# A change to a kernel

A Trainium2 kernel in Tile. Each change is traced through the code before it is run; then its result is given, and at the end why.

## The inputs

From the reference program:

~~~python
D_MODEL = 1024
BATCH = 1
SEQ = 1024
DEPTH = 1
HEAD_DIM = 64
NA_HEADS = 8
NA_WIDTH = NA_HEADS * HEAD_DIM
NA_KH = 8
NA_KW = 16
GRID_W = 64
SWA_Q_HEADS = 8
SWA_KV_HEADS = 2
SWA_WIDTH = SWA_Q_HEADS * HEAD_DIM
SWA_KV_WIDTH = SWA_KV_HEADS * HEAD_DIM
SWA_WINDOW = 128
SWA_BLOCK = 128
ROPE_THETA = 10000.0
MIX_WIDTH = NA_WIDTH + SWA_WIDTH
LN_EPS = 1e-5
MASK_VALUE = -1e30
SECTION_WIDTHS = (NA_WIDTH, NA_WIDTH, NA_WIDTH, NA_WIDTH, SWA_WIDTH, SWA_KV_WIDTH, SWA_KV_WIDTH, SWA_WIDTH)
IN_WIDTH = sum(SECTION_WIDTHS)
SPLIT_POINTS = tuple(sum(SECTION_WIDTHS[:i + 1]) for i in range(len(SECTION_WIDTHS) - 1))
DEEPNORM_ALPHA = (2.0 * DEPTH) ** 0.25
DEEPNORM_BETA = (8.0 * DEPTH) ** -0.25
kernel_name = "hymba_natten_swa_deepnorm_encoder"
_drawn_inputs = setup_inputs
def setup_inputs(seed: int = 0) -> dict:
    key = jax.random.key(seed)
    k_x, k_in, k_rpb, k_sink, k_out, k_g, k_b = jax.random.split(key, 7)
    x = jax.random.normal(k_x, (BATCH, SEQ, D_MODEL), jnp.float32)
    col_scale = jnp.concatenate([
        jnp.ones((2 * NA_WIDTH,), jnp.float32),
        jnp.full((NA_WIDTH,), DEEPNORM_BETA, jnp.float32),
        jnp.ones((NA_WIDTH + SWA_WIDTH + SWA_KV_WIDTH,), jnp.float32),
        jnp.full((SWA_KV_WIDTH,), DEEPNORM_BETA, jnp.float32),
        jnp.ones((SWA_WIDTH,), jnp.float32),
    ])
    w_in = jax.random.normal(k_in, (DEPTH, D_MODEL, IN_WIDTH), jnp.float32) * (D_MODEL ** -0.5) * col_scale
    rel_pos_bias = 0.02 * jax.random.normal(k_rpb, (DEPTH, NA_HEADS, 2 * NA_KH - 1, 2 * NA_KW - 1), jnp.float32)
    sink_logits = 0.5 * jax.random.normal(k_sink, (DEPTH, SWA_Q_HEADS), jnp.float32)
    w_out = jax.random.normal(k_out, (DEPTH, MIX_WIDTH, D_MODEL), jnp.float32) * (MIX_WIDTH ** -0.5) * DEEPNORM_BETA
    ln_gain = 1.0 + 0.02 * jax.random.normal(k_g, (DEPTH, D_MODEL), jnp.float32)
    ln_bias = 0.02 * jax.random.normal(k_b, (DEPTH, D_MODEL), jnp.float32)
    return {"x": x, "w_in": w_in, "rel_pos_bias": rel_pos_bias, "sink_logits": sink_logits,
            "w_out": w_out, "ln_gain": ln_gain, "ln_bias": ln_bias}
def setup_inputs(seed=0):
    import zlib
    import numpy as np
    out = dict(_drawn_inputs(seed))
    spreads = {}
    factors = {'rel_pos_bias': 64.0, 'sink_logits': 64.0, 'ln_gain': 7.316, 'ln_bias': 7.415}
    for name, (base, spread) in spreads.items():
        noise = np.random.default_rng([zlib.crc32(name.encode()), seed]).standard_normal(out[name].shape)
        drawn = base * np.exp(spread * noise) if base else spread * noise
        out[name] = __import__('jax').numpy.asarray(drawn.astype(out[name].dtype))
    for name, factor in factors.items():
        out[name] = (out[name] * factor).astype(out[name].dtype)
    return out
~~~

## The kernel

This version passes the check below. Parts that the changes do not touch are left out, as marked.

~~~python
from contextlib import ExitStack
import concourse.bass as bass
import concourse.tile as tile
from concourse import mybir
from concourse.masks import make_identity
F32 = mybir.dt.float32
F32R = mybir.dt.float32r
F16 = mybir.dt.float16
I32 = mybir.dt.int32
BF16 = mybir.dt.bfloat16
AF = mybir.ActivationFunctionType
ALU = mybir.AluOpType
S = 1024
D = 1024
HD = 64
GW = 64
ROWS = 16
KT = D // 128
ALPHA = 2.0 ** 0.25
EPS = 1e-5
NEG = -1e30
PSCALE = 2.0 ** 14
QSCALE = 2.0 ** -15
LTT, LPP, BP, BH, BR, ND, NA, NX, F1 = 1, 6, 2, 9, 5, 1, 1, 6, 0.2
NSPLIT, NP = 6, 2
ORDER = ["zb0", "z0", "zb1", "kb", "qb0", "z1", "qb1", "zb2", "qb2", "k0", "qb3", "zb3", "q0", "k1", "q1",
         "k2", "q2", "z2", "k3", "q3", "z3"]
NPRO = 6
NS = 21 - NPRO
ZPRO = (0, 1, 2, 5)
ZSUM = (1, 5, 11, 14)
NR = 8
FILL = ORDER[NPRO:]
FILL_AT = [0, 8, 17, 25, 33, 41, 49, 57, 66, 74, 81, 89, 97, 105, 112, 121, 123.5, 126, 128, 131, 136]
ZTAG = {"z3": "zv", "zb3": "zc", "z2": "zs", "zb1": "zd", "zb2": "ze"}
X1AT = 4
Z3_END = 119
WIN_AT = [186, 202, 218, 234]
VA_AT = [46, 49, 52, 55]
VA_STEP = [(0, 1, 1), (0, 1, 3), (1, 0, 1), (1, 0, 3)]
WO_TAG = ("wor", "wor", "raw", "raw") + ("wr",) * 5 + ("wor", "wor", "raw", "raw", "raw", "wr", "wr")
M_AT = [105, 112, 118, 120]
WO_PRE = (9, 10, 12, 13, 14, 15)
WO_MAX = 56
EO = (4, 5, 6, 7, 0, 1, 2, 3)
WO_AT = [67, 71, 75, 79, 128, 129, 130, 131]
WO_LD = [18, 22, 26, 30, 36, 39, 42, 45, 48, 112, 116, 33, 130, 130]
WIN0 = (0, 8, 24, 40)
WINW = (24, 32, 32, 24)
NROW = (11, 12)
NKEY = tuple(12 * w for w in WINW)
BOFF = (0, 23 * WINW[0], 23 * WINW[0], 23 * (WINW[0] + WINW[1]))
BTOT = 23 * (WINW[0] + WINW[1] + WINW[3])
ROPE_PERM = list(range(0, 16)) + list(range(32, 48)) + list(range(16, 32)) + list(range(48, 64))
SWAP = list(range(16, 32)) + list(range(0, 16))
def hybrid_block(ctx, tc, xT, x, wt, wv, wo, bias, sink, gain, lbias, cos, sin, bmask, out):
    nc = tc.nc
    PS = bass.MemoryType.PSUM
    const = ctx.enter_context(tc.tile_pool(name="const", bufs=1))
    big = ctx.enter_context(tc.tile_pool(name="big", bufs=8))
    wp = ctx.enter_context(tc.tile_pool(name="wp", bufs=3))
    zp = ctx.enter_context(tc.tile_pool(name="zp", bufs=1))
    dram = ctx.enter_context(tc.tile_pool(name="dram", bufs=1, space=bass.MemoryType.DRAM))
    ps2 = ctx.enter_context(tc.tile_pool(name="ps2", bufs=2, space=PS))
    ps1 = ctx.enter_context(tc.tile_pool(name="ps1", bufs=1, space=PS))
    def bank(tag):
        bufs = {"pj": 2, "s": 4, "t": 2}[tag]
        return (ps1 if bufs == 1 else ps2).tile([128, 512], F32, tag=tag, name=f"ps_{tag}", bufs=bufs)
    vd = dram.tile([4, S, 256], F16, name="vd")
    vwin = [dram.tile([4, ROWS, WINW[b] * 256], F16, name=f"vwin{b}") for b in range(4)]
    taken = [0]
    def big_tile(name, shape=(128, 2, 512), dt=F32R):
        n = taken[0]
        taken[0] += 1
        tag = "big" if n < 8 or 16 <= n < 24 or n >= 32 + NS else "big2"
        return big.tile(list(shape), dt, tag=tag, name=name)
    xh, xl, x16h, x16l = {}, {}, {}, {}
    for half in range(2):
# ... lines 79 to 82 left out
    def zslot(name, tag="z"):
        return zp.tile([128, S], F32, tag=tag, name=name, bufs=3 if tag == "z" else 1)
    identf = const.tile([128, 128], F32, name="identf")
    make_identity(nc, identf)
    vb = zp.tile([128, 8, 2, 2, HD], F16, tag="zv", name="vb", bufs=1)
    vsc = const.tile([128, 1], F32, name="vsc")
    vrs = const.tile([128, 1], F32, name="vrs")
    vscb = const.tile([128, 2], F32, name="vscb")
    invt = const.tile([128, 2], F32, name="invt")
    NT = len(ORDER)
    xsc = const.tile([128, 1], F32, name="xsc")
    xrs = const.tile([128, 1], F32, name="xrs")
    NW = NPRO + 1
    wm = const.tile([128, 2 * NPRO + NS], F32, name="wm")
    wg = const.tile([128, NW], F32, name="wg")
    wsc = const.tile([128, NW], F32, name="wsc")
    inv = const.tile([128, NW], F32, name="inv")
    sg = const.tile([128, 3], F32, name="sg")
    cs = const.tile([128, 2, 128], F32, name="cs")
    zc = const.tile([128, 4], F32, name="zc")
    zg = const.tile([128, 1], F32, name="zg")
    msc = const.tile([128, 1], F32, name="msc")
    zcol = const.tile([128, 3], F32, name="zcol")
    wom = const.tile([128, 16], F32, name="wom")
    wog = const.tile([128, 1], F32, name="wog")
    wos = const.tile([128, 1], F32, name="wos")
    oinv = const.tile([128, 1], F32, name="oinv")
    rsg = const.tile([128, 1], F32, name="rsg")
    junk = zp.tile([128, 2048], BF16, tag="ze", name="junk", bufs=1)
    ones = const.tile([128, 128], BF16, name="ones")
    bm = const.tile([128, 384], F32, name="bm")
    sk = const.tile([128, 8], F32, name="sk")
    nsk = const.tile([128, 8], F32, name="nsk")
    raws, parts, tiles = {}, {}, {}
    def stk(kind):
        if kind == "q":
            return tiles["kq"].tile([128, S], F16, tag="qs", name="qs", bufs=4)
        return tiles["kq"].tile([128, S], F16, tag="ks", name="ks", bufs=8)
    ENG = ("act", "dve", "pool", "sp")
    queues = {e: [] for e in ENG}
    clock = {"step": None}
    class Op:
        def __init__(self, eng, fn, deps, prio):
            self.eng, self.fn, self.deps, self.step = eng, fn, [d for d in deps if d is not None], None
            self.prio, self.born, self.lag = prio, clock["step"], 2 if eng == "sp" else 0
        def emit(self):
            self.fn()
            self.step = -1 if clock["step"] is None else clock["step"]
    def enq(eng, fn, *deps, prio=1, after=0):
        op = Op(eng, fn, deps, prio)
        if clock["step"] is not None:
            queues[eng].append(op)
        elif after:
            events.setdefault(ran[0] + after, []).append(op.emit)
        else:
            op.emit()
        return op
    ran, events = [0], {}
    def pop(eng, n, top=1):
        q = queues[eng]
        ready = [op for op in q if op.prio <= top and all(d.step is not None and d.step + d.lag < clock["step"] for d in op.deps)]
        for op in sorted(ready, key=lambda op: op.prio)[:n]:
            q.remove(op)
            op.emit()
    def need(*ops):
        for op in ops:
            if op.step is None:
                need(*op.deps)
                queues[op.eng].remove(op)
                op.emit()
    NH = 2 * len(ORDER)
    NL = NH - 2 * NR
    def w_load(m):
        if m < NL:
            raw = wp.tile([128, 4, 128], F32, tag="wr", name=f"wr{m}", bufs=5)
            nc.sync.dma_start(raw, wt[m // 2, m % 2])
            raws[m] = raw
    def w_split(m):
        if m >= NH:
            return
        def hi():
            h = wp.tile([128, 4, 128], F16, tag="wh", name=f"wh{m}", bufs=4)
            l = wp.tile([128, 4, 128], F16, tag="wl", name=f"wl{m}", bufs=4)
            parts[m] = (h, l)
            nc.scalar.activation(h, raws[m], AF.Copy, scale=scale)
        def lo():
            h, l = parts[m]
            raw = raws.pop(m)
            nc.gpsimd.tensor_scalar(raw, raw, scale, 1.0, op0=ALU.mult, op1=ALU.mult)
            nc.gpsimd.tensor_sub(l, raw, h)
        g = min(m // 2, NPRO)
        scale = wsc[:, g:g + 1]
        o = enq("act", hi, load_ops.get(("w", m)), prio=0.5)
        o = enq("pool", lo, o, prio=0.5)
        w_ops[m] = o
        if m + 5 < NL:
            load_ops["w", m + 5] = enq("sp", lambda: w_load(m + 5), o)
    w_ops, stk_ops, load_ops = {}, {}, {}
    def w_scan(m):
        if m // 2 in ZPRO:
            nc.vector.tensor_reduce(cs[:, m % 2, :], raws[m].rearrange("p k c -> p c k"), axis=mybir.AxisListType.X,
                                    op=ALU.add, apply_absolute_value=True)
            return
        nc.scalar.activation(junk[:, :512], raws[m].rearrange("p k c -> p (k c)"), AF.Abs, accum_out=wm[:, m:m + 1])
    def w_scale(n):
        g, v = wg[:, n:n + 1], inv[:, n:n + 1]
        c, m = (2 * n, 2) if n < NPRO else (2 * NPRO, NS)
        ps = bank("t")
        if n in ZPRO:
            m = 128
            for i in range(2):
                nc.tensor.matmul(ps[:, :m], ones, cs[:, i, :].bitcast(BF16)[:, 1::2], start=(i == 0), stop=(i == 1))
        else:
            nc.tensor.matmul(ps[:, :m], ones, wm.bitcast(BF16)[:, 2 * c + 1:2 * (c + m):2], start=True, stop=True)
        nc.vector.tensor_reduce(g, ps[:, :m], axis=mybir.AxisListType.X, op=ALU.max if n >= NPRO or n in ZPRO else ALU.add)
        nc.vector.tensor_scalar_max(g, g, 2.0 ** -30)
        nc.vector.tensor_scalar(v.bitcast(I32), g.bitcast(I32), 0x7F800000, None, op0=ALU.bitwise_and)
        nc.vector.tensor_scalar(wsc[:, n:n + 1].bitcast(I32), v.bitcast(I32), 0x7F800000, None, op0=ALU.bitwise_xor)
        nc.vector.tensor_scalar(v, v, xrs, 0.5, op0=ALU.mult, op1=ALU.mult)
        nk, nq = ORDER.index("kb"), ORDER.index("qb0")
        if n >= NPRO - 1:
            i = n - NPRO + 1
            nc.vector.tensor_scalar(vscb[:, i:i + 1], v, vsc, 0.5, op0=ALU.mult, op1=ALU.mult)
            nc.vector.tensor_scalar_mul(invt[:, i:i + 1], v, 0.5)
        if n == NPRO:
            for i, (a, b) in enumerate(((nk, nq), (nk, NPRO), (NPRO, NPRO))):
                nc.vector.tensor_scalar(sg[:, i:i + 1], inv[:, a:a + 1], inv[:, b:b + 1], -0.125 / QSCALE ** 2,
                                        op0=ALU.mult, op1=ALU.mult)
            nc.vector.reciprocal(rsg, sg[:, 2:3])
    stks = {}
    def own(kind, p, j):
        if (kind, p, j) not in stks:
            stks[kind, p, j] = stk(kind)
        return stks[kind, p, j]
    def split_hl(h, l, src, scaled, eng):
        def hi():
            if scaled:
                nc.scalar.activation(h(), src, AF.Copy, scale=QSCALE)
            else:
                nc.scalar.copy(h(), src)
        def lo():
            if scaled:
                nc.vector.scalar_tensor_tensor(l(), src, QSCALE, h(), op0=ALU.mult, op1=ALU.subtract)
            else:
                (nc.gpsimd if eng == "pool" else nc.vector).tensor_sub(l(), src, h())
        return hi, lo
    def split_q(p, half, src, dep=None):
        sl = slice(512 * half, 512 * half + 512)
        ops = []
        prio = 0 if dep is None else 1
        eng = "pool" if dep and clock["step"] is not None else "dve"
        for j in range(2):
            a, o = slice(64 * j, 64 * j + 64), slice(64 - 64 * j, 128 - 64 * j)
# ... lines 236 to 238 left out
            ops.append(enq(eng, lo, o1, prio=prio, after=32 if dep else 0))
            stk_ops.setdefault((p, j, half), []).append(ops[-1])
        return ops
    def split_k(p, half, src, dep=None):
        sl = slice(512 * half, 512 * half + 512)
        ops = []
        prio = 0 if dep is None else 1
        eng = "pool" if dep and clock["step"] is not None else "dve"
        for j in range(2):
            a, o = slice(64 * j, 64 * j + 64), slice(64 - 64 * j, 128 - 64 * j)
            hi, lo = split_hl(lambda j=j, a=a: own("kh", p, j)[a, sl], lambda j=j, a=a: own("kl", p, j)[a, sl],
                              src[a], dep is None, eng)
            def dup_(w, j=j, a=a, o=o):
                t = own(w, p, j)
                nc.gpsimd.tensor_copy(t[o, sl], t[a, sl])
# ... lines 254 to 260 left out
    def rope(ps, half):
        live = clock["step"] is not None
        sl = slice(512 * half, 512 * half + 512)
        eng, mul = ("pool", nc.gpsimd) if live else ("dve", nc.vector)
        raw = tiles["ap"].tile([128, 512], F32, tag="va", name="rp_raw", bufs=6)
        sw = tiles["ap"].tile([128, 512], F32, tag="va", name="rp_sw", bufs=6)
        o1 = enq("act", lambda: nc.scalar.activation(raw, ps, AF.Copy, scale=QSCALE), prio=0)
        o2 = enq("dve", lambda: nc.vector.stream_shuffle(sw, raw, SWAP), o1, after=2)
        o3 = enq(eng, lambda: mul.tensor_mul(raw, raw, tiles["cos"][:, sl]), o2, after=3)
        o4 = enq(eng, lambda: mul.tensor_mul(sw, sw, tiles["sin"][:, sl]), o2, after=3)
        o5 = enq(eng, lambda: mul.tensor_add(raw, raw, sw), o3, o4, after=4)
        return raw, o1, o5
    def evac(name, half, ps):
        sl = slice(512 * half, 512 * half + 512)
        kind = name.rstrip("0123")
        p = int(name[-1]) if name[-1].isdigit() else 0
        n = ORDER.index(name)
        if kind in ("kb", "qb"):
            raw, o1, o5 = rope(ps, half)
# ... lines 280 to 289 left out
        if half == 0:
            zt[e] = zslot(f"z{e}", ZTAG.get(name, "z"))
        if name in ORDER[:3]:
            nc.scalar.activation(zt[e][:, sl], ps, AF.Silu, scale=inv[:, n:n + 1])
            return []
        half_inv = invt[:, 0:1] if n < NPRO else invt[:, 1:2]
        o = enq("act", lambda: nc.scalar.activation(zt[e][:, sl], ps, AF.Tanh, scale=half_inv), prio=0)
        o2 = enq("dve", lambda: nc.vector.scalar_tensor_tensor(
            zt[e][:, sl], zt[e][:, sl], 1.0, ps, op0=ALU.add, op1=ALU.mult), o, prio=0)
        stk_ops.setdefault(name, []).append(o2)
        return [o2]
    def z_col(e):
        i = 0 if e in (4, 0, 5) else 1 if e == 1 else 2
        return zcol[:, i:i + 1]
    groups = []
    def new_group():
        if len(groups) >= 2:
            need(*groups[-2])
        return bank("pj")
    def project(name):
        n = ORDER.index(name)
        w_split(2 * n + 2)
        for half in range(2):
            ps = new_group()
            for k in range(KT):
                if k % 4 == 0:
                    need(w_ops[2 * n + k // 4])
                h, l = parts[2 * n + k // 4]
                if n + 2 < NPRO and half == 0 and k == 4:
                    w_scan(2 * n + 4)
                if n + 2 < NPRO and half == 1 and k == 0:
                    w_scan(2 * n + 5)
                if half == 0 and k == 4:
                    w_split(2 * n + 3)
                if n + 2 < NPRO and half == 1 and k == 6:
                    w_scale(n + 2)
                for i, (a, b) in enumerate(((h, x16h), (h, x16l), (l, x16h))):
                    mv = b[half, k]
                    if name[0] == "q" and name[1] != "b":
                        mv = mv.rearrange("p (r b c) -> p b r c", b=4, r=8)
                    nc.tensor.matmul(ps, a[:, k % 4, :], mv,
                                     start=(k == 0 and i == 0), stop=(k == KT - 1 and i == 2))
                    if not (k == KT - 1 and i == 2):
                        yield
            groups.append(evac(name, half, ps))
            yield
    fill = []
    def run_to(c):
        while ran[0] < c:
            pump(1)
            ran[0] += 1
            for fn in events.pop(ran[0], ()):
                fn()
    def pump(n):
        while n > 0 and fill:
            try:
                next(fill[0])
                n -= 1
            except StopIteration:
                fill.pop(0)
    WO_SEQ = [(e, a) for a in range(2) for e in EO[:4]] + [(e, a) for e in EO[4:] for a in range(2)]
    wo_raw = {}
    wo_junk = wp.tile([128, 512], BF16, name="wo_junk", bufs=1)
    def wo_scan(n):
        nc.scalar.activation(wo_junk, wo_raw[n], AF.Abs, accum_out=wom[:, n:n + 1])
    ordered = ExitStack()
    with ExitStack() as vctx:
        vp = vctx.enter_context(tc.tile_pool(name="vp", bufs=2))
        vw = vctx.enter_context(tc.tile_pool(name="vw", bufs=1))
        wvh, wvl = [], []
        warm = vp.tile([128, 128], F16, name="warm", bufs=1)
        nc.vector.memset(warm, 0.0)
        ps = bank("t")
        for _ in range(27):
            nc.tensor.matmul(ps[:, :128], warm, warm, start=True, stop=True)
        nc.vector.memset(ones, 2.0 ** -13)
        def load_x(half, k, cuts=(0, 512)):
            raw = vp.tile([128, 512], F32, tag="xr", name="xraw", bufs=4)
            for q, a, b in zip((nc.scalar, nc.sync) if len(cuts) == 3 else (nc.sync,), cuts, cuts[1:]):
                q.dma_start(raw[:, a:b], xT[half, k, :, a:b])
                yield
            for a, b in zip(cuts, cuts[1:]):
                (nc.scalar.copy if len(cuts) == 2 else nc.vector.tensor_copy)(xh[half, k][:, a:b], raw[:, a:b])
                yield
            for a, b in zip(cuts, cuts[1:]):
                nc.vector.tensor_sub(xl[half, k][:, a:b], raw[:, a:b], xh[half, k][:, a:b].bitcast(F32))
                yield
        def load_wv(k, cuts=(0, 640)):
            raw = vp.tile([128, 640], F32, tag="wvr", name="wvraw", bufs=3)
# ... lines 379 to 381 left out
            h = vw.tile([128, 640], F32R, name=f"wvh{k}")
            l = vw.tile([128, 640], F32R, name=f"wvl{k}")
# ... lines 384 to 391 left out
        def interleave(*gens):
            gens = list(gens)
            while gens:
                gens = [g for g in gens if next(g, g) is not g]
        def v_mms(ps, t, a, k, passes=(0, 1, 2)):
            ts = slice(128 * (t % 4), 128 * (t % 4) + 128)
            cs = slice(320 * a, 320 * a + 320)
            for i in passes:
                lh, rh = ((xh, wvh), (xl, wvh), (xh, wvl))[i]
                nc.tensor.matmul(ps[:, :320], lh[t // 4, k][:, ts], rh[k][:, cs],
                                 start=(k == 0 and i == 0), stop=(k == KT - 1 and i == 2))
        AXX = mybir.AxisListType.X
        xm = const.tile([128, 16], F32, name="xm")
        gm = const.tile([128, 1], F32, name="gm")
        def x_max(half, k):
            i = 8 * half + k
            nc.vector.tensor_reduce(xm[:, i:i + 1], xh[half, k].bitcast(F32), axis=AXX, op=ALU.max,
                                    apply_absolute_value=True)
        staged = [0]
        def stage(name):
            tag = ("xr", "xr", "xr", "xr", "wvr", "wvr", "wvr", "vt", "vt", "vt")[staged[0] % 10]
            staged[0] += 1
            if tag == "xr":
                return vp.tile([128, 512], F32, tag="xr", name=name, bufs=4)
            return vp.tile([128, 640], F32, tag=tag, name=name, bufs=3)[:, :512]
        def x_scale():
            ps = bank("t")
            nc.tensor.transpose(ps[:, :128], gm.to_broadcast([128, 128]), identf)
            nc.vector.tensor_reduce(gm, ps[:, :128], axis=AXX, op=ALU.max)
            nc.vector.tensor_scalar_max(gm, gm, 2.0 ** -16)
            nc.vector.tensor_scalar(xrs.bitcast(I32), gm.bitcast(I32), 0x7F800000, None, op0=ALU.bitwise_and)
            nc.vector.tensor_scalar_mul(xrs, xrs, 2.0 ** -14)
            nc.vector.reciprocal(xsc, xrs)
        x2raw = {}
        x2 = [(h, k) for h in range(2) for k in range(KT)]
        def x2_load(j):
            if j < len(x2):
                x2raw[j] = stage("xraw2")
                nc.sync.dma_start(x2raw[j], xT[x2[j]])
        def x16_part(j):
# ... lines 432 to 442 left out
            else:
                nc.vector.scalar_tensor_tensor(l, raw, xsc, h, op0=ALU.mult, op1=ALU.subtract)
        v32 = [vw.tile([128, 640], F32, name=f"v32_{t}") for t in range(8)]
        vm = vw.tile([128, 8], F32, name="vm")
        def v_out(ps, t, a):
            cs = slice(320 * a, 320 * a + 320)
            nc.scalar.copy(v32[t][:, cs], ps[:, :320])
        def v_max(t):
            nc.vector.tensor_reduce(vm[:, t:t + 1], v32[t], axis=AXX, op=ALU.max, apply_absolute_value=True)
        tags = ("pj", "pj", "s", "s", "t", "t", "s", "s")
        banks = [bank(t) for t in tags]
        ordered.enter_context(tc.manual_schedule())
        first = load_wv(0, (0, 320, 640)), load_x(0, 0, (0, 256, 512))
# ... lines 456 to 475 left out
        nc.sync.dma_start(sk, sink)
        for nm, src, tag in (("cos", cos, "zc"), ("sin", sin, "zs")):
            tiles[nm] = zslot(nm, tag)
            nc.sync.dma_start(tiles[nm], src)
# ... lines 480 to 483 left out
        for k in range(KT):
            x_max(1, k)
        nc.vector.tensor_reduce(gm, xm, axis=AXX, op=ALU.max)
        for i in range(8):
            if i in (0, 1):
                w_scan(2 * i)
                w_scan(2 * i + 1)
            if i == 5:
                nc.vector.tensor_scalar_mul(nsk, sk, -1.0)
            ps = bank(tags[i])
            for k in range(KT):
                v_mms(ps, 4 + i // 2, i % 2, k)
                if i == 1 and k == 2:
                    x_scale()
                if i in (2, 3) and k == 4:
                    w_scale(i - 2)
            if 1 <= i < 5:
                for j in range(4 * (i - 1), 4 * (i - 1) + 4):
                    x16_part(j)
                    x2_load(j + 10)
            v_out(ps, 4 + i // 2, i % 2)
# ... lines 505 to 510 left out
        vg = const.tile([128, 1], F32, name="vg")
        def v_scale():
            nc.vector.tensor_reduce(vg, vm, axis=AXX, op=ALU.max)
            ps = bank("s")
            nc.tensor.transpose(ps[:, :128], vg.to_broadcast([128, 128]), identf)
            nc.vector.tensor_reduce(vg, ps[:, :128], axis=AXX, op=ALU.max)
            nc.vector.tensor_scalar_max(vg, vg, 2.0 ** -60)
            nc.vector.tensor_scalar(vsc.bitcast(I32), vg.bitcast(I32), 0x7F800000, None, op0=ALU.bitwise_and)
            nc.vector.tensor_scalar_mul(vsc, vsc, 2.0 ** -14)
            nc.vector.reciprocal(vrs, vsc)
            nc.vector.tensor_scalar_mul(vsc, vsc, 1.0 / PSCALE)
        vts = {}
        def v_part(t):
            if t > 0:
                vt, v3 = vts.pop(t - 1)
                nc.vector.scalar_tensor_tensor(vt[:, :, 1, :], v3, vrs, vt[:, :, 0, :], op0=ALU.mult, op1=ALU.subtract)
                nc.vector.tensor_copy(vb[:, t - 1], vt[:, 8:10])
                nc.sync.dma_start(
                    vd[:, 128 * (t - 1):128 * t, :].rearrange("q p e -> p q e"),
                    vt[:, 0:8].rearrange("p (q h) i e -> p q (h i e)", h=2))
            if t < 8:
                vt = vp.tile([128, 10, 2, HD], F16, tag=("vt", "wvr")[t % 2], name=f"vt{t}", bufs=3)
                v3 = v32[t].rearrange("p (h e) -> p h e", e=HD)
                nc.scalar.activation(vt[:, :, 0, :], v3, AF.Copy, scale=vrs)
                vts[t] = vt, v3
        sums = {}
        def sum_load(i):
            if i < NS:
                sums[i] = big_tile(f"ws{i}", (128, 2, 4, 128), F32)
                nc.sync.dma_start(sums[i], wt[NPRO + i].rearrange("h p k c -> p h k c"))
        def sum_w(i):
            t, c = sums[i].rearrange("p h k c -> p (h k c)"), 2 * NPRO + i
            if i >= NS - NR:
                for h in range(2):
                    raws[2 * (NPRO + i) + h] = sums[i][:, h]
            if i not in ZSUM:
                nc.scalar.activation(junk[:, :1024], t, AF.Abs, accum_out=wm[:, c:c + 1])
            else:
                nc.vector.tensor_reduce(cs[:, 0, :], sums[i].rearrange("p h k c -> p c (h k)"), axis=AXX, op=ALU.add,
                                        apply_absolute_value=True)
                nc.vector.tensor_reduce(wm[:, c:c + 1], cs[:, 0, :], axis=AXX, op=ALU.add)
                ps = bank("t")
                nc.tensor.matmul(ps[:, :128], ones, cs[:, 0, :].bitcast(BF16)[:, 1::2], start=True, stop=True)
                j = ZSUM.index(i)
                nc.vector.tensor_reduce(zc[:, j:j + 1], ps[:, :128], axis=AXX, op=ALU.max)
            sum_load(i + 4)
        def at(c, fn, *a):
            events.setdefault(c, []).append(lambda: fn(*a))
        def m_scale():
            nc.vector.tensor_reduce(zg, zc, axis=AXX, op=ALU.max)
            for n in ZPRO:
                nc.vector.tensor_max(zg, zg, wg[:, n:n + 1])
            nc.vector.tensor_scalar_max(zg, zg, 2.0 ** -30)
            nc.vector.tensor_mul(zg, zg, gm)
            nc.vector.tensor_mul(zg, zg, vg)
            nc.vector.tensor_scalar_mul(zg, zg, 2.0 ** 13 / 60000.0)
            nc.vector.reciprocal(msc, zg)
            for i, t in enumerate((vsc, vscb[:, 0:1], vscb[:, 1:2])):
                nc.vector.tensor_mul(zcol[:, i:i + 1], t, msc)
        def wo_pre_load(i):
            if i < len(WO_PRE):
                n = WO_PRE[i]
                e, a = WO_SEQ[n]
                wo_raw[n] = wp.tile([128, 512], F32, tag="wos", name=f"wos{n}", bufs=3)
                nc.sync.dma_start(wo_raw[n], wo[e, :, 512 * a:512 * a + 512])
        def wo_pre(i):
            wo_scan(WO_PRE[i])
            wo_raw.pop(WO_PRE[i])
            wo_pre_load(i + 3)
        at(16, v_scale)
        at(226, m_scale)
        for i in range(3):
            at(172, wo_pre_load, i)
        for i in range(len(WO_PRE)):
            at(204 + 13 * i, wo_pre, i)
        for t in range(9):
            at(30 + 8 * t, v_part, t)
        for i in range(4):
            sum_load(i)
        for i in range(NS):
            at(14 + 14 * i, sum_w, i)
        at(219, w_scale, NPRO)
        fill.extend(project(n) for n in ORDER[:NPRO])
        run_to(100)
    rawp = ctx.enter_context(tc.tile_pool(name="rawp", bufs=3, reuse_waits="tile"))
    actx = ExitStack()
    tiles["kq"] = actx.enter_context(tc.tile_pool(name="kq", bufs=4, reuse_waits="tile"))
    ap = actx.enter_context(tc.tile_pool(name="ap", bufs=3, reuse_waits="tile"))
    tiles["ap"] = ap
    va = {}
    def window(b):
        bulk["last"] = bulk["step"]
        nc.sync.dma_start(vwin[b], vd.rearrange("q (r c) e -> q r (c e)", c=GW)[
            :, :, 256 * WIN0[b]:256 * (WIN0[b] + WINW[b])])
    def gather_v(p, b):
        w = WINW[b]
        t = ap.tile([128, 4, 256], F16, tag="va", name=f"va{p}_{b}", bufs=6)
        bulk["last"] = bulk["step"]
        nc.sync.dma_start(t[:4 * w], vwin[b][p].rearrange("(g i) (c e) -> (i c) g e", g=4, e=256))
        va[p, b] = t
    def unit_list():
        us = []
        for p in range(4):
            for j in range(2):
                for i in range(8):
                    us.append(("b", p, j, i, i % 2 == 1))
        for p in range(4):
            for j in range(2):
                for b in range(4):
                    for half in range(2):
                        us.append(("a", p, j, (b, half), half == 1))
        return us
    units = unit_list()
    split = [ap.tile([128, 3, 2, 128], F16, name=f"split{i}", bufs=1) for i in range(NSPLIT)]
    sns = [ap.tile([128, 388], F32, name=f"sn{i}", bufs=1) for i in range(2)]
    for t in split:
        nc.gpsimd.memset(t, 0.0)
    LD = 7
# ... lines 629 to 631 left out
    def geom(u):
        g, p, j, t, _ = u
        if g == "a":
            b, half = t
            w = WINW[b]
            return NKEY[b], [4 * w] * 3
        lo, hi = max(t - 1, 0), min(t + 2, 8)
        return 128 * (hi - lo), [128] * (hi - lo)
    def stage_load(u, i):
        g, p, j, t, _ = u
        n, _c = geom(u)
        if g == "a":
            b, half = t
            if half == 0 and b != 2:
                bulk["last"] = clock["step"] + 1
                bt = ap.tile([128, 23 * WINW[1]], F32, tag="bs", name="bias", bufs=BR)
# ... lines 648 to 657 left out
    def stage_qk(u):
        g, p, j, t, _ = u
        n, _c = geom(u)
        ps = bank("s")
# ... lines 662 to 687 left out
        nm = ap.tile([128, 1], F32, tag="nm", name="nm", bufs=6)
# ... lines 689 to 694 left out
    def stage_exp(u):
        n, _c = geom(u)
        m = n + 1 if u[0] == "b" else n
        sn, nm = st.pop((u, "sn")), st.pop((u, "nm"))
        pt = st.pop((u, "ps"))
        k = units.index(u) % 4
        if k == 0:
            st["sm"] = ap.tile([128, 4], F32, tag="sm", name="sm", bufs=4)
        sm = st["sm"]
        st[units.index(u) // 4, "sm"] = sm
        nc.scalar.activation(pt[:, :m], sn[:, :m], AF.Exp, bias=nm, scale=-1.0, accum_out=sm[:, k:k + 1])
        st[u, "p"] = pt
    def stage_tr(u):
        g, p, j, t, _ = u
        n, ch = geom(u)
        pt = st.pop((u, "p"))
        c, m = ch[0], len(ch)
        hl = split[units.index(u) % NSPLIT]
        src = pt[:, :n].rearrange("p (k c) -> p k c", c=c)
        nc.scalar.activation(hl[:, :m, 0, :c], src, AF.Copy, scale=PSCALE)
        nc.vector.scalar_tensor_tensor(hl[:, :m, 1, :c], src, PSCALE, hl[:, :m, 0, :c],
                                       op0=ALU.mult, op1=ALU.subtract)
        tr = ap.tile([128, 6, 128], F16, tag="tr", name="tr", bufs=BH)
        nc.sync.dma_start(tr[:, :2 * m, :], hl[:, :m].rearrange("p k i c -> p (k i c)"), transpose=True)
        st[u, "tr"] = tr
    def quad(q):
        g, p, j, t, _ = units[4 * q]
        return g, p, j, t // 4 if g == "b" else t[0] // 2
    def stage_pv(q):
        ps = st[q, "o"] = bank("t")
# ... lines 725 to 741 left out
    def stage_on(q):
        g, p, j, h = quad(q)
        ps = st.pop((q, "o"))
        ri = ap.tile([128, 4], F32, tag="ri", name="ri", bufs=4)
        nc.vector.reciprocal(ri, st.pop((q, "sm")))
        if j == 0:
            on[g, p, h] = ap.tile([128, 4, 2, HD], F32, tag="on", name="on", bufs=2)
        nc.vector.tensor_mul(on[g, p, h][:, :, j, :], ps[:, :4 * HD].rearrange("p (m e) -> p m e", e=HD),
                             ri.unsqueeze(2).to_broadcast([128, 4, HD]))
    def stage_ot(q):
        g, p, j, h = quad(q)
        if j == 0:
            return
        need(*stk_ops.get(f"zb{p}" if g == "b" else f"z{p}", ()))
        ps = bank("t")
        o = on.pop((g, p, h))
        for i in range(4):
            nc.tensor.transpose(ps[:, 128 * i:128 * i + 128], o[:, i].rearrange("p h e -> p (h e)"), identf)
        if g == "b":
            z = zt[4 + p][:, 512 * h:512 * h + 512]
            nc.vector.scalar_tensor_tensor(z, ps, z_col(4 + p), z, op0=ALU.mult, op1=ALU.mult)
        else:
            for i in range(2):
                b = 2 * h + i
                z = zt[p].rearrange("p (r c) -> p r c", c=GW)[:, :, 16 * b:16 * b + 16]
                src = ps[:, 256 * i:256 * i + 256].rearrange("p (r c) -> p r c", c=16)
                nc.vector.scalar_tensor_tensor(z, src, z_col(p), z, op0=ALU.mult, op1=ALU.mult)
    for b in range(4):
        at(WIN_AT[b], window, b)
    run_to(48 * NPRO)
    fill.extend(project(n) for n in FILL)
    FILL_N = [48] * len(FILL) + [9, 9, 6, 12, 24]
    pumped = [0]
    def pump_to(u):
        n = 0
        for k, c in enumerate(FILL_N):
            u0, u1 = FILL_AT[k], FILL_AT[k + 1]
            n += int(c * min(max((u - u0) / (u1 - u0), 0), 1))
        pump(n - pumped[0])
        pumped[0] = max(n, pumped[0])
    mh, ml = {}, {}
    def m_alloc(e, pool):
        if pool is big:
            t = big_tile(f"m{e}", (128, 2, S), F16)
        else:
            t = pool.tile([128, 2, S], F16, tag="m", name=f"m{e}", bufs=4)
        mh[e], ml[e] = t[:, 0, :], t[:, 1, :]
    def m_split(e, sl, hi, lo):
        hi(mh[e][:, sl], zt[e][:, sl])
        lo(ml[e][:, sl], zt[e][:, sl], mh[e][:, sl])
    wo_parts, wo_pair = {}, [None]
    def wo_max():
        nc.vector.tensor_reduce(wog, wom, axis=mybir.AxisListType.X, op=ALU.max)
    def wo_turn():
        ps = bank("t")
        nc.tensor.transpose(ps[:, :128], wog.to_broadcast([128, 128]), identf)
        wo_parts["max"] = ps
    def wo_scale():
        nc.vector.tensor_reduce(wog, wo_parts.pop("max")[:, :128], axis=mybir.AxisListType.X, op=ALU.max)
        nc.vector.tensor_scalar_max(wog, wog, 2.0 ** -30)
        nc.vector.tensor_scalar(wog.bitcast(I32), wog.bitcast(I32), 0x7F800000, None, op0=ALU.bitwise_and)
        nc.vector.reciprocal(wos, wog)
        nc.vector.tensor_scalar_mul(wos, wos, 2.0 ** 14)
        nc.vector.tensor_scalar(oinv, zg, wog, 2.0 ** -14 / ALPHA, op0=ALU.mult, op1=ALU.mult)
    def wo_load(n):
        if n < 16:
            tag = WO_TAG[n]
            pool, bufs = (rawp, 3) if tag == "raw" else (wp, {"wr": 5, "wor": 2}[tag])
            raw = pool.tile([128, 512], F32, tag=tag, name=f"wor{n}", bufs=bufs)
            e, a = WO_SEQ[n]
            nc.sync.dma_start(raw, wo[e, :, 512 * a:512 * a + 512])
            wo_raw[n] = raw
    wo_ops = {}
    def wo_split(n):
        def hi():
            if n < 8:
                if n % 2 == 0:
                    wo_pair[0] = big_tile(f"wo{n}", (128, 2, 2, 512), F16)
                t = wo_pair[0][:, n % 2]
            else:
                t = tiles["fp"].tile([128, 2, 512], F16, tag="wo", name=f"wo{n}", bufs=8)
            wo_parts[n] = [t[:, 0, :], t[:, 1, :]]
            nc.scalar.activation(wo_parts[n][0], wo_raw[n], AF.Copy, scale=wos)
        def lo():
            h, l = wo_parts[n]
            raw = wo_raw.pop(n)
            if q == "dve":
                nc.vector.scalar_tensor_tensor(l, raw, wos, h, op0=ALU.mult, op1=ALU.subtract)
            else:
                nc.gpsimd.tensor_scalar(raw, raw, wos, 1.0, op0=ALU.mult, op1=ALU.mult)
                nc.gpsimd.tensor_sub(l, raw, h)
        q = "dve" if n % 3 == 2 else "pool"
        o = enq("act", hi, load_ops.get(("wo", n)))
        o = enq(q, lo, o)
        wo_ops[n] = o
# ... lines 837 to 839 left out
    def m_queue(e):
        m_alloc(e, big)
        m_ops[e] = []
        for h in (slice(0, 512), slice(512, S)):
            o = enq("act", lambda h=h: nc.scalar.copy(mh[e][:, h], zt[e][:, h]))
            m_ops[e].append(enq("pool", lambda h=h: nc.gpsimd.tensor_sub(
                ml[e][:, h], zt[e][:, h], mh[e][:, h]), o))
    LT, LP = LTT, LPP
    LO = LP + 4
    Q30 = LP + 3 + 4 * (len(units) // 4 - 2)
    NU = len(units)
    def out_mms(t, a, ps, es, c=None):
        w = 512 if c is None else 256
        o = 0 if c is None else 256 * c
        ts, cs = slice(128 * t, 128 * t + 128), slice(o, o + w)
        ps = ps[:, o:o + w]
        for e in es:
            n = WO_SEQ.index((e, a))
            if n in wo_ops:
                need(wo_ops[n], *m_ops.get(e, ()))
            woh, wol = wo_parts[n]
            for i, (lh, rh) in enumerate(((mh[e], woh), (mh[e], wol), (ml[e], woh))):
# ... lines 862 to 865 left out
    def out_head(ts, es, tag):
        for t in ts:
            if tag == "pj":
                obank[t, 0] = new_group()
                groups.append([])
            elif tag is not None:
                obank[t, 0] = bank(tag)
        for e in es:
            for t in ts:
                yield from out_mms(t, 0, obank[t, 0], [e])
    def final():
        actx.close()
        fp = ctx.enter_context(tc.tile_pool(name="fp", bufs=2, reuse_waits="tile"))
        eps = fp.tile([128, 1], F32, name="eps", bufs=1)
# ... lines 880 to 893 left out
        def x_load(t):
            if t < 8:
                xrs[t] = fp.tile([128, D], F32, tag="xr", name="xr", bufs=NX)
                nc.sync.dma_start(xrs[t], x[t])
        def residual(t, a, ps, c=None):
            if a == 0:
                stats[t] = fp.tile([128, 4, 6], F32, tag="stats", name="stats")
            for k in range(2) if t == 7 and c is None else (c,):
                w = 512 if k is None else 256
                o = 0 if k is None else 256 * k
                xv = xrs[t][:, 512 * a + o:512 * a + o + w]
                nc.vector.scalar_tensor_tensor(xv, ps[:, o:o + w], oinv, xv, op0=ALU.mult, op1=ALU.add)
                nc.vector.bn_stats(stats[t][:, a if k is None else 2 * a + k, :], xv)
        def row_stats(t):
            mv = fp.tile([128, 2], F32, tag="mv", name="mv")
            nc.vector.bn_aggr(mv, stats[t][:, :4 if t == 7 else 2, :])
            sd = fp.tile([128, 1], F32, tag="sd", name="sd")
            nc.scalar.activation(sd, mv[:, 1:2], AF.Sqrt, bias=eps, scale=ALPHA ** 2)
            return mv, sd
        def row_scale(mv, sd):
            rstd = fp.tile([128, 1], F32, tag="rstd", name="rstd")
            nc.vector.reciprocal(rstd, sd)
            nmr = fp.tile([128, 1], F32, tag="nmr", name="nmr")
            nc.vector.scalar_tensor_tensor(nmr, mv[:, 0:1], -1.0, rstd, op0=ALU.mult, op1=ALU.mult)
            return rstd, nmr
# ... lines 919 to 948 left out
        def finish(t, a, ps):
            residual(t, a, ps)
            halves.setdefault(t, set()).add(a)
            for n in range(normed[0], t + 1):
                if n < 7 and len(halves.get(n, ())) == 2:
                    norm(n)
                    x_load(n + NX)
                    normed[0] += 1
# ... lines 957 to 970 left out
        ps = bank(next(tags))
# ... lines 972 to 983 left out
    def gain_load():
        gain_tile.append(zslot("gb"))
        nc.sync.dma_start(gain_tile[0], gain.partition_broadcast(128))
    clock["step"] = 0
    scan_ops = []
    for i in range(-LD, NU + LO):
# ... lines 990 to 996 left out
        if i in VA_AT:
            gather_v(0, VA_AT.index(i))
        for n in range(len(WO_LD)):
            if WO_LD[n] == i:
                load_ops["wo", n] = enq("sp", lambda n=n: wo_load(n), wo_ops.get({9: 0, 10: 1, 12: 2, 13: 3}.get(n)),
                                        w_ops.get(17 + n if 4 <= n <= 8 else None))
                if n not in WO_PRE:
                    scan_ops.append(enq("act", lambda n=n: wo_scan(n), load_ops["wo", n]))
        if i == WO_MAX:
            need(*scan_ops)
            wo_max()
        for n in range(len(WO_AT)):
            if WO_AT[n] == i:
                wo_split(n)
        if i == 131:
            enq("sp", gain_load, *m_ops[4])
        if i in M_AT:
            m_queue(4 + M_AT.index(i))
        if bulk["last"] != i or (queues["sp"] and i - queues["sp"][0].born > 2):
            pop("sp", 1 if i < 118 else 3)
        if i < NU:
            u = units[i]
# ... lines 1019 to 1024 left out
        if i >= Q30 + 2:
            q, m = (NU // 4 - 2, i - Q30 - 2) if i < Q30 + 4 else divmod(i - LP - 3, 4)
        elif i >= Q30:
            q, m = -1, 0
        if m == 0 and 0 <= q - 1 < NU // 4:
            stage_ot(q - 1)
        if m == 0 and 0 <= q < NU // 4:
            stage_pv(q)
        if i > Z3_END:
            pop("dve", 1, 0)
        if 0 <= i - LT < NU:
            stage_tr(units[i - LT])
        if i == WO_MAX + 2:
            wo_turn()
        if i == WO_MAX + 3:
            wo_scale()
        pump_to(i + F1)
        if 0 <= q < NU // 4:
            g, p, j, h = quad(q)
            if g == "a" and p < 3 and (j, h, m) in VA_STEP:
                gather_v(p + 1, VA_STEP.index((j, h, m)))
        if m == 1 and 0 <= q < NU // 4:
            stage_on(q)
        pop("dve", ND if i < M_AT[1] else 2)
        if i < NU:
            stage_exp(units[i])
        pop("act", NA if i < M_AT[0] and len(queues["act"]) < 5 else 2)
        pop("pool", NP)
        pump_to(i + 1)
    pump(10 ** 6)
# ... lines 1055 to 1058 left out
def _host(inputs):
# ... lines 1060 to 1082 left out
    for half in range(2):
        for b in (0, 1, 3):
            r, c = rr + 8 * half, cc + 16 * b
            kr = np.repeat(np.arange(NROW[half]) + 4 * half, WINW[b])
            kc = np.tile(np.arange(WINW[b]) + WIN0[b], NROW[half])
# ... lines 1088 to 1101 left out
    sg = np.tile(np.repeat([-1.0, 1.0], 16), 2)
    arr["cos"] = np.tile(c[f], (2, 1)).astype(np.float32)
    arr["sin"] = np.tile(s[f] * sg[:, None], (2, 1)).astype(np.float32)
# ... lines 1105 to 1107 left out
_NAMES = ["xT", "x", "wt", "wv", "wo", "bias", "sink", "gain", "lbias", "cos", "sin", "bmask"]
def kernel(**inputs):
# ... lines 1110 to 1114 left out
    for name in _NAMES:
        a = host[name]
        arrays[f"in_{name}"] = a
        args.append(nc.dram_tensor(f"in_{name}", a.shape, mybir.dt.from_np(a.dtype), kind="ExternalInput").ap())
    o = nc.dram_tensor("out_0", (1024, 1024), F32, kind="ExternalOutput").ap()
# ... lines 1120 to 1124 left out
~~~

## The check

Each version is built for the chip and then run in the instruction-level simulator with its race detector on. The run must end, and the outputs must be finite and agree with the reference within bounds. A version can fail by a data race, a semaphore race, a deadlock, NaN or inf, wrong values, a read of memory that it has not written, or a refusal by the build. The simulator fills memory that was never written with NaN and refuses most reads of bytes that still belong to an earlier tile. Tile gives a tile its slot at its first write; tiles of one tag take their slots in the order in which the code first writes them, while other ready work may be reordered; a deadlock over slots is found when the kernel is built.

## Change 1, to the kernel above

~~~diff
--- before.py
+++ after.py
@@ -29,6 +29,7 @@
 NS = 21 - NPRO
 ZPRO = (0, 1, 2, 5)
 ZSUM = (1, 5, 11, 14)
+DSUM = (4, 7)
 NR = 8
 FILL = ORDER[NPRO:]
 FILL_AT = [0, 8, 17, 25, 33, 41, 49, 57, 66, 74, 81, 89, 97, 105, 112, 121, 123.5, 126, 128, 131, 136]
@@ -41,7 +42,7 @@
 WO_TAG = ("wor", "wor", "raw", "raw") + ("wr",) * 5 + ("wor", "wor", "raw", "raw", "raw", "wr", "wr")
 M_AT = [105, 112, 118, 120]
 WO_PRE = (9, 10, 12, 13, 14, 15)
-WO_MAX = 56
+WO_MAX = 53
 EO = (4, 5, 6, 7, 0, 1, 2, 3)
 WO_AT = [67, 71, 75, 79, 128, 129, 130, 131]
 WO_LD = [18, 22, 26, 30, 36, 39, 42, 45, 48, 112, 116, 33, 130, 130]
@@ -98,7 +99,7 @@
     wsc = const.tile([128, NW], F32, name="wsc")
     inv = const.tile([128, NW], F32, name="inv")
     sg = const.tile([128, 3], F32, name="sg")
-    cs = const.tile([128, 2, 128], F32, name="cs")
+    cs = const.tile([128, 4, 128], BF16, name="cs")
     zc = const.tile([128, 4], F32, name="zc")
     zg = const.tile([128, 1], F32, name="zg")
     msc = const.tile([128, 1], F32, name="msc")
@@ -178,20 +179,29 @@
         if m + 5 < NL:
             load_ops["w", m + 5] = enq("sp", lambda: w_load(m + 5), o)
     w_ops, stk_ops, load_ops = {}, {}, {}
+    scrap = wp.tile([128, S], BF16, name="scrap", bufs=1)
+    zabs = {}
+    def z_abs(n):
+        return junk[:, S * (zabs[n] % 2):S * (zabs[n] % 2) + S]
     def w_scan(m):
+        out = scrap[:, :512]
         if m // 2 in ZPRO:
-            nc.vector.tensor_reduce(cs[:, m % 2, :], raws[m].rearrange("p k c -> p c k"), axis=mybir.AxisListType.X,
-                                    op=ALU.add, apply_absolute_value=True)
-            return
-        nc.scalar.activation(junk[:, :512], raws[m].rearrange("p k c -> p (k c)"), AF.Abs, accum_out=wm[:, m:m + 1])
+            zabs.setdefault(m // 2, len(zabs))
+            out = z_abs(m // 2)[:, 512 * (m % 2):512 * (m % 2) + 512]
+        nc.scalar.activation(out, raws[m].rearrange("p k c -> p (k c)"), AF.Abs, accum_out=wm[:, m:m + 1])
+    def z_tree(n):
+        if n in zabs:
+            a = z_abs(n).rearrange("p (k c) -> p k c", c=128)
+            nc.vector.tensor_add(a[:, 0:4], a[:, 0:4], a[:, 4:8])
+            nc.vector.tensor_add(a[:, 0:2], a[:, 0:2], a[:, 2:4])
+            nc.vector.tensor_add(cs[:, zabs[n] % 4], a[:, 0], a[:, 1])
     def w_scale(n):
         g, v = wg[:, n:n + 1], inv[:, n:n + 1]
         c, m = (2 * n, 2) if n < NPRO else (2 * NPRO, NS)
         ps = bank("t")
         if n in ZPRO:
             m = 128
-            for i in range(2):
-                nc.tensor.matmul(ps[:, :m], ones, cs[:, i, :].bitcast(BF16)[:, 1::2], start=(i == 0), stop=(i == 1))
+            nc.tensor.matmul(ps[:, :m], ones, cs[:, zabs[n] % 4], start=True, stop=True)
         else:
             nc.tensor.matmul(ps[:, :m], ones, wm.bitcast(BF16)[:, 2 * c + 1:2 * (c + m):2], start=True, stop=True)
         nc.vector.tensor_reduce(g, ps[:, :m], axis=mybir.AxisListType.X, op=ALU.max if n >= NPRO or n in ZPRO else ALU.add)
@@ -321,7 +331,9 @@
                     w_scan(2 * n + 5)
                 if half == 0 and k == 4:
                     w_split(2 * n + 3)
-                if n + 2 < NPRO and half == 1 and k == 6:
+                if n + 2 < NPRO and half == 1 and k == 3:
+                    z_tree(n + 2)
+                if n + 2 < NPRO and half == 1 and k == 7:
                     w_scale(n + 2)
                 for i, (a, b) in enumerate(((h, x16h), (h, x16l), (l, x16h))):
                     mv = b[half, k]
@@ -349,9 +361,8 @@
                 fill.pop(0)
     WO_SEQ = [(e, a) for a in range(2) for e in EO[:4]] + [(e, a) for e in EO[4:] for a in range(2)]
     wo_raw = {}
-    wo_junk = wp.tile([128, 512], BF16, name="wo_junk", bufs=1)
     def wo_scan(n):
-        nc.scalar.activation(wo_junk, wo_raw[n], AF.Abs, accum_out=wom[:, n:n + 1])
+        nc.scalar.activation(scrap[:, :512], wo_raw[n], AF.Abs, accum_out=wom[:, n:n + 1])
     ordered = ExitStack()
     with ExitStack() as vctx:
         vp = vctx.enter_context(tc.tile_pool(name="vp", bufs=2))
@@ -495,6 +506,8 @@
                 v_mms(ps, 4 + i // 2, i % 2, k)
                 if i == 1 and k == 2:
                     x_scale()
+                if i in (1, 2) and k == 4:
+                    z_tree(i - 1)
                 if i in (2, 3) and k == 4:
                     w_scale(i - 2)
             if 1 <= i < 5:
@@ -538,21 +551,28 @@
             if i < NS:
                 sums[i] = big_tile(f"ws{i}", (128, 2, 4, 128), F32)
                 nc.sync.dma_start(sums[i], wt[NPRO + i].rearrange("h p k c -> p h k c"))
+        zps = {}
+        def z_sum(n):
+            zps[n] = bank("t")
+            nc.tensor.matmul(zps[n][:, :128], ones, cs[:, zabs[n] % 4], start=True, stop=True)
+        def z_max(n):
+            j = ZSUM.index(n - NPRO)
+            nc.vector.tensor_reduce(zc[:, j:j + 1], zps.pop(n)[:, :128], axis=AXX, op=ALU.max)
         def sum_w(i):
             t, c = sums[i].rearrange("p h k c -> p (h k c)"), 2 * NPRO + i
             if i >= NS - NR:
                 for h in range(2):
                     raws[2 * (NPRO + i) + h] = sums[i][:, h]
-            if i not in ZSUM:
-                nc.scalar.activation(junk[:, :1024], t, AF.Abs, accum_out=wm[:, c:c + 1])
+            if i in DSUM:
+                nc.vector.tensor_reduce(wm[:, c:c + 1], t, axis=AXX, op=ALU.add, apply_absolute_value=True)
+            elif i in ZSUM:
+                n = NPRO + i
+                zabs[n] = len(zabs)
+                nc.scalar.activation(z_abs(n), t, AF.Abs, accum_out=wm[:, c:c + 1])
+                for d, fn in ((23, z_tree), (47, z_sum), (51, z_max)):
+                    at(ran[0] + d, fn, n)
             else:
-                nc.vector.tensor_reduce(cs[:, 0, :], sums[i].rearrange("p h k c -> p c (h k)"), axis=AXX, op=ALU.add,
-                                        apply_absolute_value=True)
-                nc.vector.tensor_reduce(wm[:, c:c + 1], cs[:, 0, :], axis=AXX, op=ALU.add)
-                ps = bank("t")
-                nc.tensor.matmul(ps[:, :128], ones, cs[:, 0, :].bitcast(BF16)[:, 1::2], start=True, stop=True)
-                j = ZSUM.index(i)
-                nc.vector.tensor_reduce(zc[:, j:j + 1], ps[:, :128], axis=AXX, op=ALU.max)
+                nc.scalar.activation(scrap, t, AF.Abs, accum_out=wm[:, c:c + 1])
             sum_load(i + 4)
         def at(c, fn, *a):
             events.setdefault(c, []).append(lambda: fn(*a))
@@ -578,17 +598,17 @@
             wo_raw.pop(WO_PRE[i])
             wo_pre_load(i + 3)
         at(16, v_scale)
-        at(226, m_scale)
+        at(256, m_scale)
         for i in range(3):
-            at(172, wo_pre_load, i)
+            at(200, wo_pre_load, i)
         for i in range(len(WO_PRE)):
-            at(204 + 13 * i, wo_pre, i)
+            at(231 + 10 * i, wo_pre, i)
         for t in range(9):
             at(30 + 8 * t, v_part, t)
         for i in range(4):
             sum_load(i)
         for i in range(NS):
-            at(14 + 14 * i, sum_w, i)
+            at(14 + 14 * i, sum_w, {13: 14, 14: 13}.get(i, i))
         at(219, w_scale, NPRO)
         fill.extend(project(n) for n in ORDER[:NPRO])
         run_to(100)
@@ -796,13 +816,16 @@
         ps = bank("t")
         nc.tensor.transpose(ps[:, :128], wog.to_broadcast([128, 128]), identf)
         wo_parts["max"] = ps
-    def wo_scale():
-        nc.vector.tensor_reduce(wog, wo_parts.pop("max")[:, :128], axis=mybir.AxisListType.X, op=ALU.max)
-        nc.vector.tensor_scalar_max(wog, wog, 2.0 ** -30)
-        nc.vector.tensor_scalar(wog.bitcast(I32), wog.bitcast(I32), 0x7F800000, None, op0=ALU.bitwise_and)
-        nc.vector.reciprocal(wos, wog)
-        nc.vector.tensor_scalar_mul(wos, wos, 2.0 ** 14)
-        nc.vector.tensor_scalar(oinv, zg, wog, 2.0 ** -14 / ALPHA, op0=ALU.mult, op1=ALU.mult)
+    def wo_scale(i):
+        if i == 0:
+            nc.vector.tensor_reduce(wog, wo_parts.pop("max")[:, :128], axis=mybir.AxisListType.X, op=ALU.max)
+            nc.vector.tensor_scalar_max(wog, wog, 2.0 ** -30)
+        elif i == 1:
+            nc.vector.tensor_scalar(wog.bitcast(I32), wog.bitcast(I32), 0x7F800000, None, op0=ALU.bitwise_and)
+            nc.vector.reciprocal(wos, wog)
+        else:
+            nc.vector.tensor_scalar_mul(wos, wos, 2.0 ** 14)
+            nc.vector.tensor_scalar(oinv, zg, wog, 2.0 ** -14 / ALPHA, op0=ALU.mult, op1=ALU.mult)
     def wo_load(n):
         if n < 16:
             tag = WO_TAG[n]
@@ -1034,10 +1057,10 @@
             pop("dve", 1, 0)
         if 0 <= i - LT < NU:
             stage_tr(units[i - LT])
-        if i == WO_MAX + 2:
+        if i == WO_MAX + 9:
             wo_turn()
-        if i == WO_MAX + 3:
-            wo_scale()
+        if WO_MAX + 10 <= i < WO_MAX + 13:
+            wo_scale(i - WO_MAX - 10)
         pump_to(i + F1)
         if 0 <= q < NU // 4:
             g, p, j, h = quad(q)
~~~

### Trace

1. Hunks in order.
 - `DSUM = (4, 7)`: two weight sums move to VectorE. `WO_MAX` goes from 56 to 53.
 - `cs` becomes [128,4,128] BF16 (1024 bytes, as before).
 - `scrap` [128,1024] BF16 is new in `wp`; `zabs`, `z_abs`, `z_tree` are new; `w_scan` uses ScalarE for every group. `junk` becomes two halves of 1024.
 - `w_scale` does one matmul from a `cs` row.
 - `project` calls `z_tree(n+2)` at half 1, k=3, and `w_scale(n+2)` at k=7 instead of 6.
 - `wo_junk` goes; `wo_scan` writes `scrap`.
 - The V loop calls `z_tree(0)` and `z_tree(1)`.
 - `sum_w` is rewritten with `z_sum` and `z_max` (PSUM tag "t").
 - `m_scale`, `wo_pre_load` and `wo_pre` move later; sums 13 and 14 swap.
 - `wo_scale` is cut in three, at WO_MAX+10 to +12; `wo_turn` is at WO_MAX+9.

2. Which index does each group get? It is `len(zabs)` at first call. One projection is 48 steps, 24 per half, 3 per k. Groups 0 and 1 are scanned in the V loop: 0 and 1. Group 2 is scanned in project 0, about step 12: 2. `sum_w(1)` runs at 28, so n=7 gets 3. `sum_w(5)` at 84 gives n=11 index 4. Group 5 is scanned in project 3, about step 156: 5. `sum_w(11)` at 168 gives n=17 index 6. Sum 14 runs in position 13 at 196, so n=20 gets 7. In `zabs[n] = len(zabs)` the length is taken before insertion, so eight distinct indices result.

3. Is a half of `junk` overwritten before its tree reads it? Half 0: n=0, n=2 (tree about 33), n=11 (84, tree 107), n=17 (168, tree 191). Half 1: n=1, n=7 (28, tree 51), n=5 (scans 156 and 168, tree about 177), n=20 (196, tree 219). Every tree is issued before the next writer of its half. The accesses are ordinary tile accesses, which Tile orders. No overlap survives.

4. Rows of `cs`, modulo 4: rows 0 to 3 serve n=0, 1, 2, 7, then n=11, 5, 17, 20. Row 2 is read by `w_scale(2)` near 45 and rewritten at 191. Row 3 is read by `z_sum(7)` at 75 and rewritten at 219. Row 1 is written about 177 and read by `w_scale(5)` about 189. Row 0 is written at 107 and read at 131. All reads precede the rewrite.

5. First writes. `w_scan(0)` and `w_scan(1)` run at V-loop i=0; `z_tree(0)` at i=1, k=4; `w_scale(0)` at i=2. `w_scan(2)` and `(3)` at i=1, `z_tree(1)` at i=2, `w_scale(1)` at i=3. For n=2, halves 512·0 and 512·1 are both filled (about 12 and 24) before the tree. Groups 3 and 4 are absent from `zabs`, so `z_tree` skips them. No unwritten `junk` or `cs` is read.

6. Shapes and values. `z_abs(n)` viewed as (k c) with c=128 has 8 blocks; 4+4, 2+2, 1+1 leave 128 column sums, which is what the matmul takes: bf16 `ones` and a bf16 row. The tree is elementwise and rounds to bf16, where the old code cut fp32 to its upper half. The group bounds gain about 1% of error at most; `wsc` is a power of two taken from such a bound, and `m_scale` divides by 60000 rather than fp16's limit. The bound is a sum of absolute products, so such an error has room. In-place `a[:, 0:4]` uses identical input and output patterns, not a shifted overlap, which is the hazard the Trainium skill's VectorE page describes. This closes.

7. Does `w_scale(6)` at 219 see all of `wm` columns 12 to 26? The last sum is at 14+14·14=210, sum 13. ZSUM entries write `accum_out` to column c; DSUM entries write a fp32 reduce there. All fifteen are written before.

8. Does the swap disturb `sums`? `sum_load` remains ordered 0 to 14: sum 14 is loaded by `sum_w(10)`, sum 13 by `sum_w(9)`, and the swapped calls only ask for 17 and 18, past NS. Sums 7 to 14 stay held as `raws`, eight tiles; 8 to 14 take the slots of 0 to 6, whose readers are already emitted. Unaffected.

9. PSUM "t" has two slots. `z_sum` holds one for four steps: 75–79, 131–135, 215–219, 243–247. `w_scale` calls fall near 45, 93, 141, 189 and at 219. At 219 the list has `w_scale(6)`, registered first, then `z_max(17)`, then `z_tree(20)`: two slots at once, none waiting on a later release. No slot cycle.

10. `m_scale` at 256 follows the last `z_max` (247), and `wg` column 5 (about 189). `run_to(48 * NPRO)` reaches 288, so it and the last `wo_pre` (231+50=281) run before attention. `wos` tiles: three at 200, each `wo_pre` scans one and loads the third next, within three slots.

11. `junk` shares tag "ze" with `zb2`. `zb2` is ORDER[7], projected after step 288; the last `junk` access is 219. The slot is free by then.

12. WO_MAX=53: `need(*scan_ops)` forces any unissued load. The last, n=8, is enqueued at 48 with dependency `w_ops[25]`, which project 11 creates at its k=4, about i=43. The split of m=25 takes the `wh` slot of m=21, whose project 10 ended by 41; the `wr` load of 25 is a dependency emitted first. `need` recurses through deps, so no missing tile.

13. `wo_turn` at 62, `wo_scale` at 63, 64, 65. With `divmod(i - 9, 4)`, 62 is m=1, and old 58 was m=1, so "t" rotation is alike: turn takes the slot of the finished `stage_ot`; at 65 `stage_ot` takes the old `stage_pv` slot and `stage_pv` the turn's, released at 63. `wos` is final at 65; `wo_split(0)` is at 67. `oinv` reads `zg` from 256. Closed.

14. Space: `scrap` adds 2 KiB, `wo_junk` frees 1 KiB; net 1 KiB. The total cannot be formed, as tiles in left-out lines are unseen. Engines: no GpSimd touches PSUM; the new reduce and adds are VectorE on SBUF.

15. Weighing: no fault found. The riskiest new access is the halved `junk`, closed by `zabs[n] % 2` against the step times in step 3. The residual risk is the extra 1 KiB and unseen lines. The forecast is a pass.

Verdict before the run: it passes the check (chance of passing: 87 in 100).

### Result

The version passed the check. It also gave the right result on a Trainium2 chip.

## Why change 1 passed

A near version read memory that it had not written, or went out of bounds:

~~~text
RuntimeError: Attempt to read data for sbuf tensor zc_114 (id: 36) accessed memory that's partially uninitialized
~~~

From that version to this one:

~~~diff
--- before.py
+++ after.py
@@ -557,5 +557,6 @@
             nc.tensor.matmul(zps[n][:, :128], ones, cs[:, zabs[n] % 4], start=True, stop=True)
         def z_max(n):
-            nc.vector.tensor_reduce(zc[:, zabs[n] % 4:zabs[n] % 4 + 1], zps.pop(n)[:, :128], axis=AXX, op=ALU.max)
+            j = ZSUM.index(n - NPRO)
+            nc.vector.tensor_reduce(zc[:, j:j + 1], zps.pop(n)[:, :128], axis=AXX, op=ALU.max)
         def sum_w(i):
             t, c = sums[i].rearrange("p h k c -> p (h k c)"), 2 * NPRO + i
~~~

The place easiest to break is the bookkeeping of `zc`, a [128,4] tile that `m_scale` reads whole with `nc.vector.tensor_reduce(zg, zc, ...)`. The change makes `zabs[n] % 4` the row of `cs`, and that number does not fit `zc`.

The four ZSUM groups are n = 7, 11, 17, 20, and their `zabs` values are 3, 4, 6, 7. Modulo 4 these give 3, 0, 2, 3. Column 1 would never be written, and group 20 would overwrite group 7's maximum in column 3. The near version's `zc[:, zabs[n] % 4:zabs[n] % 4 + 1]` does this, and its message, a partially uninitialized read of `zc_114`, fits column 1 read by `m_scale`. The message does not name the reader, but no other printed line reads `zc`, and the diff changes only which column `z_max` writes.

Here `j = ZSUM.index(n - NPRO)` gives 0, 1, 2, 3, so each column is written once, the last at event 247, before `m_scale` at 256. The rule, that every column read must have been written, comes from the check and the message.

The rows of `cs` may repeat, because each is read before its rewrite: row 3 is read at 75 and rewritten at 219.

The trace in hindsight. The forecast was right, but no step tested the columns of `zc`. Step 2 had the indices and step 10 placed `m_scale` after the last `z_max`; neither asked which columns were filled.



Step 13 is false: "at 65 `stage_ot` takes the old `stage_pv` slot". Quad 13 has j=0, so `stage_ot(13)` returns without a bank; `stage_pv(14)` reuses the slot of `stage_pv(13)`, not the turn's. The clause "turn takes the slot of the finished `stage_ot`" is false too: quad 12 also has j=0, so `stage_ot(12)` took no bank and the turn takes the slot of `stage_pv(12)`.

Step 14's space doubt rested on left-out lines; the passing build settles it.

To carry over. When a change adds a counter that indexes a rotating buffer, list that counter's values for every other tile it might index, and check that each column later read whole is written exactly once.
